# Output projection, MLP pipelining, step order and SBUF pool budget of a fused mLSTM and stick-breaking block

A Trainium2 kernel in Tile, reviewed for correctness before it was run.

## The reference

~~~python
import math
import jax, jax.numpy as jnp
from jax import lax
import numpy as np
D_MODEL = 1024
BATCH = 1
SEQ = 512
DEPTH = 1
H_A = 8
DQK_A = D_MODEL // 16
DV_A = D_MODEL // 8
QK_A = H_A * DQK_A
V_A = H_A * DV_A
CHUNK = 64
CONV_K = 4
H_B = 8
HD_B = D_MODEL // 8
W_B = H_B * HD_B
QBLK = 128
D_FF = 4 * D_MODEL
EPS = 1e-6
IN_SIZES = (QK_A, QK_A, V_A, V_A, H_A, H_A, W_B, W_B, W_B, D_MODEL, D_MODEL)
IN_COLS = sum(IN_SIZES)
kernel_name = "hybrid_mlstm_stickbreaking_block"
def rms_norm(x, g):
    xf = x.astype(jnp.float32)
    y = xf * lax.rsqrt(jnp.mean(xf * xf, axis=-1, keepdims=True) + EPS)
    return (y * g.astype(jnp.float32)).astype(x.dtype)
def head_rms_norm(x, g):
    xf = x.astype(jnp.float32)
    y = xf * lax.rsqrt(jnp.mean(xf * xf, axis=-1, keepdims=True) + EPS)
    return y * g.astype(jnp.float32)
def causal_conv(x, w):
    S = x.shape[1]
    xp = jnp.pad(x, ((0, 0), (CONV_K - 1, 0), (0, 0)))
    y = xp[:, 0:S] * w[0]
    for j in range(1, CONV_K):
        y = y + xp[:, j:j + S] * w[j]
    return y
def mlstm_chunkwise(q, k, v, i_pre, f_pre):
    B, S, H, _ = q.shape
    NC = S // CHUNK
    to_chunks = lambda a: jnp.moveaxis(a.astype(jnp.float32).reshape(B, NC, CHUNK, H, -1), 3, 1)
    q = to_chunks(q)
    k = to_chunks(k) * (DQK_A ** -0.5)
    v = to_chunks(v)
    gate = lambda a: jnp.moveaxis(a.astype(jnp.float32).reshape(B, NC, CHUNK, H), 3, 1)
    logf = jax.nn.log_sigmoid(gate(f_pre))
    ig = gate(i_pre)
    b = jnp.cumsum(logf, axis=-1)
    b_last = b[..., -1]
    a = b_last[..., None] - b + ig
    m_loc = jnp.max(a, axis=-1)
    w = jnp.exp(a - m_loc[..., None])
    S_loc = jnp.einsum('bhcs,bhcsk,bhcsv->bhckv', w, k, v)
    n_loc = jnp.einsum('bhcs,bhcsk->bhck', w, k)
    def step(carry, inp):
        S_prev, n_prev, m_prev = carry
        S_l, n_l, m_l, bl = inp
        m_new = jnp.maximum(bl + m_prev, m_l)
        sp = jnp.exp(bl + m_prev - m_new)
        sl = jnp.exp(m_l - m_new)
        S_new = sp[..., None, None] * S_prev + sl[..., None, None] * S_l
        n_new = sp[..., None] * n_prev + sl[..., None] * n_l
        return (S_new, n_new, m_new), (S_prev, n_prev, m_prev)
    init = (jnp.zeros_like(S_loc[:, :, 0]), jnp.zeros_like(n_loc[:, :, 0]), jnp.zeros_like(m_loc[:, :, 0]))
    xs = (jnp.moveaxis(S_loc, 2, 0), jnp.moveaxis(n_loc, 2, 0), jnp.moveaxis(m_loc, 2, 0), jnp.moveaxis(b_last, 2, 0))
    _, (S0, n0, m0) = lax.scan(step, init, xs)
    S0 = jnp.moveaxis(S0, 0, 2)
    n0 = jnp.moveaxis(n0, 0, 2)
    m0 = jnp.moveaxis(m0, 0, 2)
    causal = jnp.tril(jnp.ones((CHUNK, CHUNK), dtype=bool))
    D = jnp.where(causal, b[..., :, None] - b[..., None, :] + ig[..., None, :], -jnp.inf)
    b_inter = b + m0[..., None]
    m_t = jnp.maximum(b_inter, jnp.max(D, axis=-1))
    P = jnp.exp(D - m_t[..., None]) * jnp.einsum('bhctk,bhcsk->bhcts', q, k)
    inter = jnp.exp(b_inter - m_t)
    num = jnp.einsum('bhcts,bhcsv->bhctv', P, v) + inter[..., None] * jnp.einsum('bhctk,bhckv->bhctv', q, S0)
    den = jnp.sum(P, axis=-1) + inter * jnp.einsum('bhctk,bhck->bhct', q, n0)
    h = num / jnp.maximum(jnp.abs(den), jnp.exp(-m_t))[..., None]
    return jnp.moveaxis(h, 1, 3).reshape(B, S, H, DV_A)
def stick_breaking(q, k, v):
    S = q.shape[1]
    scale = HD_B ** -0.5
    outs = []
    for blk in range(S // QBLK):
        t0, t1 = blk * QBLK, (blk + 1) * QBLK
        z = jnp.einsum('bqhd,bshd->bhqs', q[:, t0:t1], k[:, :t1]) * scale
        t_idx = t0 + jnp.arange(QBLK)
        s_idx = jnp.arange(t1)
        strict = s_idx[None, :] < t_idx[:, None]
        log_keep = jnp.where(strict, jax.nn.log_sigmoid(-z), 0.0)
        suffix = lax.cumsum(log_keep, axis=3, reverse=True) - log_keep
        A = jnp.where(strict, jnp.exp(jax.nn.log_sigmoid(z) + suffix), 0.0)
        outs.append(jnp.einsum('bhqs,bshd->bqhd', A, v[:, :t1]))
    return jnp.concatenate(outs, axis=1)
def setup_inputs(seed: int = 0) -> dict:
    key = jax.random.key(seed)
    ks = jax.random.split(key, 15)
    n = jax.random.normal
    f32 = jnp.float32
    x = n(ks[0], (BATCH, SEQ, D_MODEL), f32)
    norm_mix_g = 1.0 + 0.1 * n(ks[1], (DEPTH, D_MODEL), f32)
    w_in = n(ks[2], (DEPTH, D_MODEL, IN_COLS), f32) * D_MODEL ** -0.5
    b_if = jnp.concatenate([0.5 * n(ks[3], (DEPTH, H_A), f32),
                            3.0 + 0.5 * n(ks[4], (DEPTH, H_A), f32)], axis=-1)
    b_gate = 0.02 * n(ks[5], (DEPTH, 2 * D_MODEL), f32)
    conv_w = n(ks[6], (DEPTH, CONV_K, 2 * QK_A), f32) * CONV_K ** -0.5
    mlstm_norm_g = 1.0 + 0.1 * n(ks[7], (DEPTH, V_A), f32)
    sb_q_norm_g = 1.0 + 0.1 * n(ks[8], (DEPTH, HD_B), f32)
    sb_k_norm_g = 1.0 + 0.1 * n(ks[9], (DEPTH, HD_B), f32)
    w_out = n(ks[10], (DEPTH, D_MODEL, D_MODEL), f32) * D_MODEL ** -0.5
    norm_mlp_g = 1.0 + 0.1 * n(ks[11], (DEPTH, D_MODEL), f32)
    w_up = n(ks[12], (DEPTH, D_MODEL, D_FF), f32) * D_MODEL ** -0.5
    w_down = n(ks[13], (DEPTH, D_FF, D_MODEL), f32) * D_FF ** -0.5
    return {"x": x, "norm_mix_g": norm_mix_g, "w_in": w_in, "b_if": b_if, "b_gate": b_gate,
            "conv_w": conv_w, "mlstm_norm_g": mlstm_norm_g, "sb_q_norm_g": sb_q_norm_g,
            "sb_k_norm_g": sb_k_norm_g, "w_out": w_out, "norm_mlp_g": norm_mlp_g,
            "w_up": w_up, "w_down": w_down}
def reference(x, norm_mix_g, w_in, b_if, b_gate, conv_w, mlstm_norm_g, sb_q_norm_g, sb_k_norm_g,
              w_out, norm_mlp_g, w_up, w_down):
    B, S, _ = x.shape
    split_idx = np.cumsum(IN_SIZES)[:-1].tolist()
    for l in range(DEPTH):
        h = rms_norm(x, norm_mix_g[l])
        p = h @ w_in[l]
        q_a, k_a, v_a, o_a, i_a, f_a, q_b, k_b, v_b, g_a, g_b = jnp.split(p, split_idx, axis=-1)
        qk_a = jax.nn.silu(causal_conv(jnp.concatenate([q_a, k_a], axis=-1), conv_w[l]))
        q_a, k_a = qk_a[..., :QK_A], qk_a[..., QK_A:]
        i_pre = i_a.astype(jnp.float32) + b_if[l, :H_A].astype(jnp.float32)
        f_pre = f_a.astype(jnp.float32) + b_if[l, H_A:].astype(jnp.float32)
        h_a = mlstm_chunkwise(q_a.reshape(B, S, H_A, DQK_A), k_a.reshape(B, S, H_A, DQK_A),
                              v_a.reshape(B, S, H_A, DV_A), i_pre, f_pre)
        h_a = head_rms_norm(h_a, mlstm_norm_g[l].reshape(H_A, DV_A)).reshape(B, S, V_A)
        y_a = jax.nn.sigmoid(o_a.astype(jnp.float32)) * h_a
        qn = head_rms_norm(q_b.reshape(B, S, H_B, HD_B), sb_q_norm_g[l])
        kn = head_rms_norm(k_b.reshape(B, S, H_B, HD_B), sb_k_norm_g[l])
        y_b = stick_breaking(qn, kn, v_b.reshape(B, S, H_B, HD_B).astype(jnp.float32)).reshape(B, S, W_B)
        gates = jax.nn.sigmoid(jnp.concatenate([g_a, g_b], axis=-1).astype(jnp.float32)
                               + b_gate[l].astype(jnp.float32))
        y = gates[..., :D_MODEL] * y_a + gates[..., D_MODEL:] * y_b
        x = x + y.astype(x.dtype) @ w_out[l]
        h2 = rms_norm(x, norm_mlp_g[l])
        x = x + jnp.square(jax.nn.relu(h2 @ w_up[l])) @ w_down[l]
    return x
_drawn_inputs = setup_inputs
def setup_inputs(seed=0):
    import zlib
    import numpy as np
    out = dict(_drawn_inputs(seed))
    spreads = {}
    factors = {'b_gate': 8.0, 'sb_q_norm_g': 3.372, 'sb_k_norm_g': 3.151}
    for name, (base, spread) in spreads.items():
        noise = np.random.default_rng([zlib.crc32(name.encode()), seed]).standard_normal(out[name].shape)
        drawn = base * np.exp(spread * noise) if base else spread * noise
        out[name] = __import__('jax').numpy.asarray(drawn.astype(out[name].dtype))
    for name, factor in factors.items():
        out[name] = (out[name] * factor).astype(out[name].dtype)
    return out
~~~

## The kernel before

This version passed the check below.

~~~python
from contextlib import ExitStack
import concourse.bass as bass
import concourse.tile as tile
from concourse import mybir
from concourse.masks import make_identity
from concourse._compat import with_exitstack
F32 = mybir.dt.float32
F32R = mybir.dt.float32r
AF = mybir.ActivationFunctionType
ALU = mybir.AluOpType
AX = mybir.AxisListType
PSUM = bass.MemoryType.PSUM
DRAM = bass.MemoryType.DRAM
P = 128
S = 512
D = 1024
NT = S // P
NK = D // P
EPS = 1e-6
BIG = float(2.0 ** 100)
SEG = ((0, 0, 512), (1, 512, 384), (3, 896, 128), (2, 1024, 256))
OFF = {j: o for j, o, _ in SEG}
LIN = 1280
AHEAD = 1500
AHEAD2 = 100
URGENT = 4000
NWARM = 5
HT = 256
PRODUCTS = {1: ("A11", "X", "B11", "x"), 2: ("A12", "Z", "B21", "x"), 5: ("S1", "X", "B12", "z"),
            3: ("S4", "Y", "B22", "z"), 6: ("S2", "X", "B22", "y"), 7: ("S3", "Y", "B12", "y"),
            4: ("A22", "X", "B21", "y")}
ORDER_W = (1, 2, 5, 3, 6, 7, 4)
TARGET = {2: ((0, 0), 1), 5: ((1, 1), 1), 3: ((0, 1), 1), 6: ((0, 1), -1), 7: ((1, 1), -1), 4: ((1, 0), 1)}
SIGN_1 = {(0, 1): -1, (1, 1): -1, (1, 0): 1}
ROWS = {"A11": (0, 0), "A12": (0, 1), "A22": (1, 1), "S1": (1, 1), "S4": (0, 1), "S2": (0, 0), "S3": (1, 0)}
DONE = {2: (0, 0), 6: (0, 1), 7: (1, 1), 4: (1, 0)}
C_QA, C_KA, C_VA, C_OA, C_I, C_F = 0, 512, 1024, 2048, 3072, 3080
C_QB, C_KB, C_VB, C_GA, C_GB = 3088, 4112, 5136, 6160, 7184
ORDER = ("qka0 r0 r1 qka1 r2 r3 qkb0 m0 r4 m1 m2 r5 m3 r6 n0 va1 T0 m4 m5 qkb1 vb0 r7 m6 oa0 s0 m7 T1 s1 ga0 "
         "n4 s2 s3 qkb2 T2 qkb3 vb1 oa1 T3 s4 s5 gb0 s6 s7 ga1 gb1").split()
@with_exitstack
def block_kernel(ctx: ExitStack, tc: tile.TileContext, x, norm_mix_g, w_in, b_if, b_gate, conv_w, mlstm_norm_g,
                 sb_q_norm_g, sb_k_norm_g, w_out, norm_mlp_g, w_up, w_down, out):
    nc = tc.nc
    act, dve, pool, pe = nc.scalar, nc.vector, nc.gpsimd, nc.tensor
    cst = ctx.enter_context(tc.tile_pool(name="cst", bufs=1))
    big = ctx.enter_context(tc.tile_pool(name="big", bufs=1))
    wp = ctx.enter_context(tc.tile_pool(name="wp", bufs=4))
    r4 = ctx.enter_context(tc.tile_pool(name="r4", bufs=12))
    sm = ctx.enter_context(tc.tile_pool(name="sm", bufs=2))
    ps_proj = ctx.enter_context(tc.tile_pool(name="ps_proj", bufs=4, space=PSUM))
    ps_a = ctx.enter_context(tc.tile_pool(name="ps_a", bufs=4, space=PSUM))
    dram = ctx.enter_context(tc.tile_pool(name="dram", bufs=1, space=DRAM))
    def f5(name):
        return at.tile([P, LIN], F32, tag="f5", name=name, bufs=3)
    def bank(name):
        return ps_a.tile([P, S], F32, tag="pa", name=name)
    def half_square(name):
        b = [bank(f"{name}{i}") for i in range(3)]
        return [(b[0], 0, 512), (b[1], 512, 512), (b[2], 1024, 256)]
    def part(banks, o, n):
        b, c, _ = banks[o // S]
        return b[:, o - c:o - c + n]
    def r5(name):
        return at.tile([P, LIN], F32R, tag="r5", name=name, bufs=4)
    def t2(tag, bufs, name):
        return at.tile([P, S], F32, tag=tag, name=name, bufs=bufs)
    last = {}
    def stage(k2, srcs, name, ahead=None, pool_raw=None):
        with tc.high_priority(offset=AHEAD if ahead is None else ahead):
            raw = (pool_raw or wp).tile([P, 2, 512], F32, tag="raw", name=f"raw_{name}{k2}",
                                        bufs=2)
            for c, ap in srcs:
                n = ap.shape[-1]
                last["load"] = nc.sync.dma_start(out=raw[:, :, c:c + n],
                                                 in_=ap.rearrange("(kk p) n -> p kk n", p=P)).ins
            hi = wp.tile([P, 2, 512], F32R, tag="whi", name=f"whi_{name}{k2}")
            lo = wp.tile([P, 2, 512], F32R, tag="wlo", name=f"wlo_{name}{k2}")
            act.copy(hi, raw)
            dve.tensor_sub(lo, raw, hi.bitcast(F32))
        return hi, lo
    def mm3(o, ah, al, bh, bl, start, stop, **kw):
        pe.matmul(o, ah, bh, start=start, stop=False, **kw)
        pe.matmul(o, ah, bl, start=False, stop=False, **kw)
        pe.matmul(o, al, bh, start=False, stop=stop, **kw)
    def chunk(name, src, transposed, lhs=None, staged=None, evac=None, gen=False):
        acc = []
        def one(o, k, wh, wl):
            kk, sl = k % 2, slice(o * P, (o + 1) * P)
            st, sp = k == 0, k == NK - 1
            if transposed:
                mm3(acc[o], wh[:, kk, sl], wl[:, kk, sl], hT[0][:, k, :], hT[1][:, k, :], st, sp)
            else:
                ah, al = (hT[0][:, k, sl], hT[1][:, k, sl]) if lhs is None else lhs(k, sl)
                mm3(acc[o], ah, al, wh[:, kk, :], wl[:, kk, :], st, sp)
        def new(o):
            acc.append(ps_proj.tile([P, S], F32, tag="pp", name=f"pp_{name}{o}"))
        if evac is not None:
            w = staged or [stage(k2, src(k2), name) for k2 in range(4)]
            def each():
                for o in range(4):
                    new(o)
                    for k in range(NK):
                        one(o, k, *w[k // 2])
                    evac(o, acc[o])
                    yield
            if gen:
                return each()
            list(each())
        else:
            for o in range(4):
                new(o)
            for k2 in range(4):
                w = stage(k2, src(k2), name)
                for k in (2 * k2, 2 * k2 + 1):
                    for o in range(4):
                        one(o, k, *w)
        return acc
    def in_cols(*parts):
        def src(k2):
            c, got = 0, []
            for c0, n in parts:
                got.append((c, w_in[0, k2 * 256:(k2 + 1) * 256, c0:c0 + n]))
                c += n
            return got
        return src
    def rows2(w, r0, c0):
        return lambda k2: [(0, w[0, r0 + k2 * 256:r0 + (k2 + 1) * 256, c0:c0 + 512])]
    def split(dst, val):
        act.copy(dst[:, 0, :], val)
        return dve.tensor_sub(dst[:, 1, :], val, dst[:, 0, :].bitcast(F32)).ins
    first = ExitStack()
    xp = first.enter_context(tc.tile_pool(name="xp", bufs=1))
    cv = first.enter_context(tc.tile_pool(name="cv", bufs=1))
    tc.keep_in_program_order(act.preload_act_table_set("sqrt_and_others"))
    warm = xp.tile([P, S], F32R, name="warm")
    dve.memset(warm[:, :].bitcast(F32), 0.0)
    gx = xp.tile([1, D], F32, name="gx")
    nc.sync.dma_start(out=gx, in_=norm_mix_g[0:1, :])
    xs, va0_src, va0_w = [], in_cols((C_VA, 512)), []
    eps = cst.tile([P, 1], F32, name="eps")
    pool.memset(eps, EPS)
    one1 = xp.tile([1, P], F32, name="one1")
    pool.memset(one1, 1.0)
    ident = cst.tile([P, P], F32, name="ident")
    make_identity(nc, ident)
    NV = 66
    vec_r = xp.tile([NV, P], F32, name="vec_r")
    for r0, n, ap in ((0, 8, mlstm_norm_g[0].rearrange("(k p) -> k p", p=P)),
                      (8, 16, b_gate[0].rearrange("(k p) -> k p", p=P)),
                      (24, 32, conv_w[0].rearrange("j (k p) -> (j k) p", p=P)),
                      (56, 1, sb_q_norm_g), (57, 1, sb_k_norm_g),
                      (58, 8, norm_mlp_g[0].rearrange("(k p) -> k p", p=P))):
        nc.gpsimd.dma_start(out=vec_r[r0:r0 + n, :], in_=ap)
    bif = cst.tile([64, 1], F32, name="bif")
    nc.gpsimd.dma_start(out=bif[0:8, :], in_=b_if[0, 0:8].rearrange("(p o) -> p o", o=1))
    nc.gpsimd.dma_start(out=bif[32:40, :], in_=b_if[0, 8:16].rearrange("(p o) -> p o", o=1))
    vec = cst.tile([P, NV], F32, name="vec")
    def col(i):
        return vec[:, i:i + 1]
    pw = bank("pw")
    for i in range(NWARM):
        pe.matmul(pw, warm[:, :P], warm, start=True, stop=True)
    gps = [ps_proj.tile([P, S], F32, tag="pp", name=f"gps{i}") for i in range(2)]
    for i in range(2):
        pe.matmul(gps[i], one1, gx[:, i * S:(i + 1) * S], start=True, stop=True)
    hT = [big.tile([P, NK, S], F32R, tag=f"hT{i}", name=f"hT{i}") for i in range(2)]
    for t in range(NT):
        xt = xp.tile([P, D], F32, name=f"x_{t}")
        nc.sync.dma_start(out=xt, in_=x[0, t * P:(t + 1) * P, :])
        xs.append(xt)
        va0_w.append(stage(t, va0_src(t), "va0", 0, xp if t < 2 else None))
    def norm_rows(t):
        jk = xp.tile([P, D], F32, tag="nx", name=f"jk{t}", bufs=3)
        r = sm.tile([P, 1], F32, tag="r1", name=f"r{t}")
        act.activation(jk, xs[t], AF.Square, accum_out=r)
        act.activation(r, r, AF.Sqrt, scale=1.0 / D, bias=eps)
        dve.reciprocal(r, r)
        xn = xp.tile([P, D], F32, tag="nx", name=f"xn{t}", bufs=3)
        for g in range(2):
            c = slice(g * S, (g + 1) * S)
            dve.scalar_tensor_tensor(xn[:, c], xs[t][:, c], r, gps[g], ALU.mult, ALU.mult)
            pt = bank(f"pt{t}{g}")
            for i in range(4):
                k = 4 * g + i
                pe.transpose(pt[:, i * P:(i + 1) * P], xn[:, k * P:(k + 1) * P], ident)
            p3 = pt[:, :].rearrange("p (k n) -> p k n", k=4)
            hi = hT[0][:, 4 * g:4 * g + 4, t * P:(t + 1) * P]
            act.copy(hi, p3)
            dve.tensor_sub(hT[1][:, 4 * g:4 * g + 4, t * P:(t + 1) * P], p3, hi.bitcast(F32))
    zer8 = cst.tile([8, 1], F32, name="zer8")
    pool.memset(zer8, 0.0)
    def gate_weights():
        wg = r4.tile([P, 2, S], F32R, tag="r4", name="wg")[:, :, :].rearrange("p w (k n) -> p (w k) n", k=4)
        pool.memset(wg.bitcast(F32), 0.0)
        for i in range(2):
            w, c = wr[:, :, 8 * i:8 * i + 8], slice(32 * i, 32 * i + 8)
            dve.tensor_copy(wg[:, :, c], w)
            dve.tensor_sub(wg[:, :, 64 + 32 * i:72 + 32 * i], w, wg[:, :, c].bitcast(F32))
        return wg
    def gates(wg):
        pg = bank("pg")
        for k in range(NK):
            for i in range(2):
                pe.matmul(pg, wg[:, k, :], hT[i][:, k, :], start=(k + i == 0), stop=(k + i == NK))
        ir = cv.tile([8, S], F32, name="ir")
        fr = cv.tile([8, S], F32, name="fr")
        for d, p0 in ((ir, 0), (fr, 32)):
            dve.tensor_scalar_add(d, pg[p0:p0 + 8, :], bif[p0:p0 + 8, :])
            dve.tensor_add(d, pg[p0 + 64:p0 + 72, :], d)
        tc.keep_in_program_order(act.preload_act_table_set("natural_log_exp_and_others"))
        e = cv.tile([8, S], F32, name="ge")
        act.activation(e, fr, AF.Abs)
        act.activation(e, e, AF.Exp, scale=-1.0)
        act.activation(e, e, AF.Ln, bias=1.0)
        lf = cv.tile([8, S], F32, name="lf")
        dve.scalar_tensor_tensor(lf, fr, 0.0, e, ALU.min, ALU.subtract)
        m = cv.tile([8, S], F32, name="m")
        dve.tensor_tensor_scan(m, lf, ir, 0.0, ALU.add, ALU.max)
        cr = cv.tile([8, LIN], F32, name="cr")
        cm = cv.tile([8, LIN], F32, name="cm")
        pc = bank("pc")
        ci = cv.tile([8, S], F32, name="ci")
        for j, o, n in SEG:
            t0 = P * j
            dve.tensor_tensor_scan(cr[:, o:o + n], lf[:, t0:], zer8[:, 0:1].to_broadcast([8, n]), 0.0,
                                   ALU.add, ALU.min)
            dve.tensor_sub(cm[:, o:o + n], cr[:, o:o + n], m[:, t0:])
        rows = dram.tile([8, LIN], F32, name="rows")
        nc.gpsimd.dma_start(out=rows, in_=cm)
        for j, o, n in SEG:
            t0 = P * j
            dve.tensor_sub(ci[:, t0:t0 + P], ir[:, t0:t0 + P], cr[:, o:o + P])
            pe.transpose(pc[:, 8 * j:8 * j + 8], ci[:, t0:t0 + P], ident[:8, :8])
        cc = cst.tile([P, 4, 8], F32, name="cc")
        dve.tensor_copy(cc, pc[:, :32].rearrange("p (j h) -> p j h", j=4))
        em = cst.tile([8, S], F32, name="em")
        dve.tensor_scalar(em, m, -1.0, 41.0, ALU.mult, ALU.min)
        act.activation(em, em, AF.Exp)
        return cc, rows, em
    v0, v1 = [], []
    def v_evac(got, name):
        def evac(o, acc):
            v = r4.tile([P, 2, S], F32R, tag="r4", name=f"{name}{o}")
            split(v, acc)
            got.append(v)
        return evac
    norm_rows(0)
    norm_rows(1)
    wr = cv.tile([P, NK, 16], F32, name="wg_r")
    nc.sync.dma_start(out=wr, in_=w_in[0, :, C_I:C_I + 16].rearrange("(k p) n -> p k n", p=P))
    va0 = chunk("va0", None, False, staged=va0_w, evac=v_evac(v0, "va0"), gen=True)
    next(va0)
    norm_rows(2)
    next(va0)
    norm_rows(3)
    wg = gate_weights()
    next(va0)
    cc, rows, em = gates(wg)
    next(va0)
    pv = bank("pv")
    pe.transpose(pv[:, :NV], vec_r, ident[:NV, :NV])
    dve.tensor_copy(vec, pv[:, :NV])
    dve.tensor_scalar_mul(vec[:, 56:57], vec[:, 56:57], float(P) ** -0.5)
    first.close()
    oh = cst.tile([P, 8, 8], F32, name="oh")
    pool.memset(oh, 0.0)
    for h in range(8):
        pool.memset(oh[:, h, h:h + 1], 1.0)
    oh_r = cst.tile([P, 8, 8], F32R, name="oh_r")
    pool.tensor_copy(oh_r, oh)
    def qka(i):
        accs = chunk(f"qka{i}", in_cols((C_QA + 256 * i, 256), (C_KA + 256 * i, 256)), True)
        with tc.high_priority(offset=AHEAD):
            xc = [t2("nat", 4, f"xc{i}{o}") for o in range(4)]
            for o, a in enumerate(accs):
                act.copy(xc[o], a)
        y = [t2("sy", 5, f"cy{i}{o}") for o in range(4)]
        for j in range(4):
            for o in range(4):
                w = col(24 + (0, 4)[o // 2] + 2 * i + o % 2 + 8 * (3 - j))
                if j == 0:
                    dve.tensor_scalar_mul(y[o], xc[o], w)
                else:
                    dve.scalar_tensor_tensor(y[o][:, j:], xc[o][:, :S - j], w, y[o][:, j:], ALU.mult, ALU.add)
        for o in range(4):
            last_sig = act.activation(xc[o], y[o], AF.Sigmoid).ins
        for o in range(4):
            dve.tensor_mul(y[o], y[o], xc[o])
        qh, ql, kk = [], [], []
        for o in range(2):
            q = r4.tile([P, 2, S], F32R, tag="r4", name=f"qh{i}{o}")
            k = r4.tile([P, 2, S], F32R, tag="r4", name=f"kk{i}{o}")
            l = r4.tile([P, 2, S], F32R, tag="r4", name=f"ql{i}{o}")
            for w, (a, b) in enumerate(((L, H), (H, L))):
                act.copy(q[a, w, :], y[o][a, :])
                dve.tensor_copy(q[b, w, :], y[o][a, :])
                pool.memset(l[b, w, :].bitcast(F32), 0.0)
                dve.tensor_sub(l[a, w, :], y[o][a, :], q[a, w, :].bitcast(F32))
                act.copy(k[a, w, :], y[2 + o][a, :])
                dve.tensor_sub(k[b, w, :], y[2 + o][a, :], k[a, w, :].bitcast(F32))
            qh.append(q)
            ql.append(l)
            kk.append(k)
        return qh, ql, kk, last_sig
    L, H = slice(0, 64), slice(64, P)
    yq = [big.tile([P, 4, S], F32, tag=f"ya{c}", name=f"yq{c}") for c in range(2)]
    ya = [yq[h // 4][:, h % 4, :] for h in range(8)]
    def decay(h, after=None):
        rb = f5(f"rb{h}")
        nc.gpsimd.dma_start(out=rb, in_=rows[h:h + 1, :].partition_broadcast(P))
        for j, o, n in SEG:
            pool.affine_select(out=rb[:, o:o + P], in_=rb[:, o:o + P], pattern=[[1, P]], compare_op=ALU.is_ge,
                               fill=-BIG, base=0, channel_multiplier=-1)
        with ExitStack() as es:
            if after is not None:
                es.enter_context(tc.issue_after(after))
            for j, o, n in SEG:
                act.activation(rb[:, o:o + n], rb[:, o:o + n], AF.Exp, bias=cc[:, j, h:h + 1])
        return rb
    def mlstm_head(h, qk, v, rb):
        qh, ql, kk, _ = qk
        pr, i = h // 2 % 2, h % 2
        z = half_square(f"za{h}_")
        for j, o, n in SEG:
            jl = slice(j * P, (j + 1) * P)
            pe.matmul(part(z, o, n), kk[pr][:, i, jl], qh[pr][:, i, j * P:], start=(j != 3), stop=False,
                      skip_group_check=True)
            pe.matmul(part(z, o, n), kk[pr][:, i, jl], ql[pr][:, i, j * P:], start=False, stop=True,
                      skip_group_check=True)
        ph, pl = r5(f"ph{h}"), r5(f"pl{h}")
        for b, c, n in z:
            e = slice(c, c + n)
            dve.scalar_tensor_tensor(rb[:, e], b[:, :n], 0.125, rb[:, e], ALU.mult, ALU.mult)
        for e in (slice(0, 512), slice(512, LIN)):
            act.copy(ph[:, e], rb[:, e])
            dve.tensor_sub(pl[:, e], rb[:, e], ph[:, e].bitcast(F32))
        s = t2("sy", 5, f"s{h}")
        pool.tensor_copy(s[:, :P], rb[:, :P])
        pool.tensor_tensor(s[:, P:], rb[:, P:S], rb[:, OFF[1]:OFF[1] + 384], ALU.add)
        pool.tensor_tensor(s[:, 256:], s[:, 256:], rb[:, OFF[2]:OFF[2] + 256], ALU.add)
        pool.tensor_tensor(s[:, 384:], s[:, 384:], rb[:, OFF[3]:OFF[3] + 128], ALU.add)
        pn = bank(f"pn{h}")
        c = slice((h % 4) * P, (h % 4 + 1) * P)
        for j, o, n in sorted(SEG):
            mm3(pn[:, j * P:], v[j][:, 0, c], v[j][:, 1, c], ph[:, o:o + n], pl[:, o:o + n], j == 0, j == 3,
                skip_group_check=True)
        act.copy(ya[h], pn)
        return s
    def mlstm_norm(h0, ssum):
        pd = bank(f"pd{h0}")
        for i in range(4):
            t = r5(f"dh{h0 + i}")[:, :D].rearrange("p (w n) -> p w n", w=2)
            split(t, ssum[i])
            for w in range(2):
                pe.matmul(pd[:8, :], oh_r[:, h0 + i, :], t[:, w, :], start=(i + w == 0), stop=(i + w == 4))
        dd = at.tile([8, S], F32, tag="dd", name=f"dd{h0}", bufs=1)
        act.activation(dd, pd[:8, :], AF.Abs)
        dve.tensor_max(dd, dd, em)
        dve.scalar_tensor_tensor(dd, dd, EPS, dd, ALU.mult, ALU.mult)
        pq = bank(f"pq{h0}")
        for i in range(4):
            sq = t2("jk", 1, f"sq{h0 + i}")
            act.activation(sq, ya[h0 + i], AF.Square)
            t = r5(f"sh{h0 + i}")[:, :D].rearrange("p (w n) -> p w n", w=2)
            split(t, sq)
            for w in range(2):
                pe.matmul(pq[:8, :], oh_r[:, h0 + i, :], t[:, w, :], start=(i + w == 0), stop=(i + w == 4))
        dve.scalar_tensor_tensor(dd, pq[:8, :], 1.0 / P, dd, ALU.mult, ALU.add)
        dve.tensor_scalar_max(dd, dd, float(2.0 ** -116))
        act.activation(dd, dd, AF.Sqrt)
        dve.reciprocal(dd, dd)
        rr = dram.tile([8, S], F32, name=f"rr{h0}")
        nc.sync.dma_start(out=rr, in_=dd)
        for i in range(4):
            rt = t2("g", 2, f"rt{h0 + i}")
            nc.sync.dma_start(out=rt, in_=rr[h0 + i:h0 + i + 1, :].partition_broadcast(P))
            dve.scalar_tensor_tensor(ya[h0 + i], ya[h0 + i], col(h0 + i), rt, ALU.mult, ALU.mult)
    def qkb(p):
        acc = chunk(f"qkb{p}", in_cols((C_QB + 256 * p, 256), (C_KB + 256 * p, 256)), False)
        nat, r = [], sm.tile([P, 4, 4], F32, tag="ssq", name=f"ssq{p}")
        for t in range(NT):
            n = t2("nat", 4, f"nat{p}{t}")
            with tc.high_priority(offset=AHEAD):
                dve.tensor_copy(n, acc[t])
            jk = t2("jk", 1, f"njk{p}{t}")
            act.activation(jk, n, AF.Square)
            dve.tensor_reduce(r[:, t, :], jk[:, :].rearrange("p (s d) -> p s d", s=4), AX.X, ALU.add)
            nat.append(n)
        act.activation(r, r, AF.Sqrt, scale=1.0 / P, bias=eps)
        dve.reciprocal(r, r)
        for t in range(NT):
            n3 = nat[t][:, :].rearrange("p (s d) -> p s d", s=4)
            dve.tensor_tensor(n3, n3, r[:, t, :].unsqueeze(2).to_broadcast([P, 4, P]), ALU.mult)
        return nat
    def sb_transpose(nat, s, g, name):
        pt = bank(f"pt_{name}")
        for t in range(NT):
            pe.transpose(pt[:, t * P:(t + 1) * P], nat[t][:, s * P:(s + 1) * P], ident)
        q = r4.tile([P, 2, S], F32R, tag="r4", name=name)
        act.activation(q[:, 0, :], pt, AF.Copy, scale=col(g))
        dve.scalar_tensor_tensor(q[:, 1, :], pt, col(g), q[:, 0, :].bitcast(F32), ALU.mult, ALU.subtract)
        return q
    def pair_T(nat, p):
        return [[sb_transpose(nat, 2 * w + i, 56 + w, f"{'qk'[w]}T{2 * p + i}") for w in range(2)] for i in range(2)]
    def sb_head(h, q, k, v):
        z = half_square(f"zb{h}_")
        for j, o, n in SEG:
            il = slice((3 - j) * P, (4 - j) * P)
            mm3(part(z, o, n), q[:, 0, il], q[:, 1, il], k[:, 0, :n], k[:, 1, :n], j != 3, True,
                skip_group_check=True)
        b, r = f5(f"b{h}"), f5(f"r{h}")
        for zz, c, n in z:
            act.activation(r[:, c:c + n], zz[:, :n], AF.Sigmoid, scale=-1.0)
            act.activation(b[:, c:c + n], zz[:, :n], AF.Sigmoid)
        for j, o, n in SEG:
            d = slice(o + n - P, o + n)
            pool.affine_select(out=b[:, d], in_=b[:, d], pattern=[[-1, P]], compare_op=ALU.is_gt, fill=0.0, base=0,
                               channel_multiplier=1)
        for j, o, n in SEG:
            kr = r[:, o:o + n][:, ::-1]
            dve.tensor_tensor_scan(kr, kr, msk[:, S - n:][:, ::-1], 1.0, ALU.mult, ALU.max)
        dve.tensor_mul(b[:, :LIN - 1], b[:, :LIN - 1], r[:, 1:LIN])
        zt = half_square(f"zt{h}_")
        for j, o, n in SEG:
            for i in range(j, 4):
                oi = OFF[3 - i] + P * j
                pe.transpose(part(zt, o + P * (i - j), P), b[:, oi:oi + P], ident)
        ah, al = r5(f"ah{h}"), r5(f"al{h}")
        for zz, c, n in zt:
            e = slice(c, c + n)
            act.copy(ah[:, e], zz[:, :n])
            dve.tensor_sub(al[:, e], zz[:, :n], ah[:, e].bitcast(F32))
        po = bank(f"po{h}")
        c = slice((h % 4) * P, (h % 4 + 1) * P)
        for j, o, n in sorted(SEG):
            mm3(po[:, j * P:], v[j][:, 0, c], v[j][:, 1, c], ah[:, o:o + n], al[:, o:o + n], j == 0, j == 3,
                skip_group_check=True)
        yb = t2("sy", 5, f"yb{h}")
        act.copy(yb, po)
        return yb
    def v_chunk(name, c0, got):
        ev = v_evac(got, name)
        accs = chunk(name, in_cols((c0, 512)), False)
        with tc.high_priority(offset=AHEAD2):
            for o, a in enumerate(accs):
                ev(o, a)
        return got
    def gate(name, c0, bias0, use, single=False):
        def evac(o, a):
            g = t2("g", 2, f"g_{name}{o}")
            if bias0 is None:
                act.activation(g, a, AF.Sigmoid)
            else:
                act.activation(g, a, AF.Sigmoid, bias=col(bias0 + o))
            use(o, g)
        for o, a in enumerate(chunk(name, in_cols((c0, 512)), True, evac=evac if single else None)):
            if not single:
                evac(o, a)
    def a_gate(i, name, c0, bias0):
        gate(f"{name}{i}", c0 + 512 * i, None if bias0 is None else bias0 + 4 * i,
             lambda o, g: dve.tensor_mul(ya[4 * i + o], ya[4 * i + o], g))
    def b_gate_(i, yb):
        if i == 0:
            Y["A11"] = r4_pair("yA11")
        else:
            for n in list(ROWS)[1:]:
                Y[n] = r4_pair(f"y{n}")
        def use(o, g):
            h = 4 * i + o
            with tc.high_priority(offset=URGENT * i):
                dve.tensor_mul(g, g, yb[o])
                dve.tensor_add(ya[h], ya[h], g)
                if i:
                    sl = slice(o, o + 1)
                    rows_split(Y, "A12", y_quad, sl)
                    rows_split(Y, "A22", y_quad, sl)
                    rows_rest(Y, y_quad, sl)
        gate(f"gb{i}", C_GB + 512 * i, 16 + 4 * i, use, single=i == 1)
        if i == 0:
            rows_split(Y, "A11", y_quad, slice(0, 4))
    def y_quad(r, c):
        return yq[c][:, :, r * HT:(r + 1) * HT]
    def r4_pair(name):
        return tuple(r4.tile([P, 4, HT], F32R, tag="r4", name=f"{name}{w}") for w in "hl")
    def rows_split(A, name, q, sl):
        (hi, lo), val = A[name], q(*ROWS[name])[:, sl, :]
        act.copy(hi[:, sl], val)
        dve.tensor_sub(lo[:, sl], val, hi[:, sl].bitcast(F32))
    def rows_rest(A, q, sl):
        a11, a12, a21, a22 = (q(r, c)[:, sl, :] for r in range(2) for c in range(2))
        dve.tensor_sub(a22, a21, a22)
        rows_split(A, "S1", q, sl)
        dve.tensor_sub(a21, a11, a21)
        dve.tensor_sub(a11, a22, a11)
        dve.tensor_add(a12, a12, a11)
        for n in ("S4", "S2", "S3"):
            rows_split(A, n, q, sl)
    late = ExitStack()
    at = late.enter_context(tc.tile_pool(name="at", bufs=1))
    msk = at.tile([P, S], F32, name="msk")
    pool.memset(msk, 0.0)
    pool.memset(msk[:, 384:], 1.0)
    pool.affine_select(out=msk[:, 384:], in_=msk[:, 384:], pattern=[[1, P]], compare_op=ALU.is_ge, fill=0.0, base=0,
                       channel_multiplier=-1)
    Y, yb, vb = {}, [None] * 8, [[], []]
    got = {}
    def step(n):
        kind, i = n[:-1], int(n[-1])
        if kind == "qka":
            got[n] = qka(i)
        elif kind == "r":
            got[n] = decay(i, got["qka1"][3] if i > 2 else None)
        elif kind == "m":
            got[n] = mlstm_head(i, got[f"qka{i // 4}"], (v0, v1)[i // 4], got[f"r{i}"])
        elif kind == "n":
            mlstm_norm(i, [got[f"m{h}"] for h in range(i, i + 4)])
        elif kind == "va":
            v_chunk("va1", C_VA + 512, v1)
        elif kind == "vb":
            v_chunk(n, C_VB + 512 * i, vb[i])
        elif kind == "qkb":
            got[n] = qkb(i)
        elif kind == "T":
            got[n] = pair_T(got[f"qkb{i}"], i)
        elif kind == "s":
            yb[i] = sb_head(i, *got[f"T{i // 2}"][i % 2], vb[i // 4])
        elif kind == "oa":
            a_gate(i, "oa", C_OA, None)
        elif kind == "ga":
            a_gate(i, "ga", C_GA, 8)
        else:
            b_gate_(i, yb[4 * i:4 * i + 4])
    for n in ORDER:
        step(n)
    late.close()
    mp = ctx.enter_context(tc.tile_pool(name="mp", bufs=1))
    acc_t = [mp.tile([P, D], F32, name=f"acc{t}") for t in range(NT)]
    for t in range(NT):
        nc.gpsimd.dma_start(out=acc_t[t], in_=x[0, t * P:(t + 1) * P, :])
    h2a = [big.tile([P, 4, 4, HT], F32R, tag=f"hT{i}", name=f"h2{i}") for i in range(2)]
    H2 = {n: (h2a[i // 2][:, 2 * (i % 2)], h2a[i // 2][:, 2 * (i % 2) + 1]) if i < 4 else
          tuple(mp.tile([P, 4, HT], F32R, name=f"h2{n}{w}") for w in "hl") for i, n in enumerate(ROWS)}
    def weights(w, r0, c0):
        def src(q, j):
            r, c = int(q[1]) - 1, int(q[2]) - 1
            return w[0, r0 + r * S + j * 256:r0 + r * S + (j + 1) * 256, c0 + c * S:c0 + (c + 1) * S].rearrange(
                "(kk p) n -> p kk n", p=P)
        return src
    def wino(name, src, A, rows, emit, small, psum, first_load=None):
        buf, sums = {}, {}
        with ExitStack() as es:
            es.enter_context(tc.high_priority(offset=AHEAD))
            if first_load is not None:
                es.enter_context(tc.issue_after(first_load))
            for b, n in (("X", "B11"), ("Z", "B21"), ("Y", "B22")):
                for j in range(2):
                    pool_, tag, bufs = (wp, "raw", 2) if b == small else (mp, "rawd", 6)
                    buf[b, j] = pool_.tile([P, 2, S], F32, tag=tag, name=f"raw_{b}{name}{j}", bufs=bufs)
                    last["load"] = nc.sync.dma_start(out=buf[b, j], in_=src(n, j)).ins
        def parts(n, t):
            hi = wp.tile([P, 2, S], F32R, tag="whi", name=f"whi_{n}")
            lo = wp.tile([P, 2, S], F32R, tag="wlo", name=f"wlo_{n}")
            act.copy(hi, t)
            dve.tensor_sub(lo, t, hi.bitcast(F32))
            return hi, lo
        for n in ORDER_W:
            a, b, more, to = PRODUCTS[n]
            with tc.high_priority(offset=AHEAD):
                if n > 3:
                    for j in range(2):
                        pool.dma_start(out=buf[b, j], in_=src(more, j), accum_op=ALU.add)
                w = [parts(f"p{n}{name}{j}", buf[b, j]) for j in range(2)]
            start = to not in sums
            if start:
                sums[to] = [psum(f"{to}{name}{t}") for t in range(2)]
            hi_a, lo_a = A[a]
            for t in range(2):
                for p in range(4):
                    (hi, lo), kk = w[p // 2], p % 2
                    if rows:
                        sl = slice(t * P, (t + 1) * P)
                        mm3(sums[to][t], hi_a[:, p, sl], lo_a[:, p, sl], hi[:, kk, :], lo[:, kk, :],
                            start and p == 0, p == 3, skip_group_check=True)
                    else:
                        for o in range(2):
                            sl = slice((2 * t + o) * P, (2 * t + o + 1) * P)
                            mm3(sums[to][t][:, o * HT:(o + 1) * HT], hi[:, kk, sl], lo[:, kk, sl], hi_a[:, p, :],
                                lo_a[:, p, :], start and p == 0 and o == 0, p == 3, skip_group_check=True)
            for t in range(2):
                with tc.high_priority(offset=URGENT):
                    emit(n, t, sums[to][t])
            yield n
    def pp(name):
        return ps_proj.tile([P, S], F32, tag="pp", name=f"pp_{name}")
    def quad(r, c, t):
        return acc_t[2 * r + t][:, c * S:(c + 1) * S]
    s1 = [mp.tile([P, S], F32, name=f"s1{t}") for t in range(2)]
    def add(o, val, sign):
        (dve.tensor_add if sign > 0 else dve.tensor_sub)(o, o, val)
    def wo_emit(n, t, p):
        if n == 1:
            act.copy(s1[t], p)
            for q, sign in SIGN_1.items():
                add(quad(*q, t), s1[t], sign)
        else:
            q, sign = TARGET[n]
            add(quad(*q, t), p, sign)
            if n in DONE:
                tt, c = 2 * q[0] + t, q[1]
                act.activation(xh[tt][:, c * S:(c + 1) * S], quad(*q, t), AF.Square, accum_out=ssq[:, tt, c:c + 1])
    xh = [mp.tile([P, D], F32, tag="xh", name=f"xh{t}", bufs=2) for t in range(NT)]
    ssq = mp.tile([P, NT, 2], F32, name="ssq")
    hq = [big.tile([P, 4, S], F32, tag=f"ya{c}", name=f"hq{c}") for c in range(2)]
    def h_quad(r, c):
        return hq[c][:, :, r * HT:(r + 1) * HT]
    def h2_rows(r):
        for t in (2 * r, 2 * r + 1):
            ss = sm.tile([P, 1], F32, tag="r1", name=f"ss{t}")
            dve.tensor_add(ss, ssq[:, t, 0:1], ssq[:, t, 1:2])
            act.activation(ss, ss, AF.Sqrt, scale=1.0 / D, bias=eps)
            dve.reciprocal(ss, ss)
            dve.tensor_scalar_mul(xh[t], acc_t[t], ss)
        for c in range(2):
            for b in range(2):
                pt = bank(f"p2_{r}{c}{b}")
                for t in range(2):
                    for o in range(2):
                        k = 4 * c + 2 * b + o
                        pe.transpose(pt[:, (2 * o + t) * P:(2 * o + t + 1) * P], xh[2 * r + t][:, k * P:(k + 1) * P],
                                     ident)
                for o in range(2):
                    k = 4 * c + 2 * b + o
                    act.activation(h_quad(r, c)[:, 2 * b + o, :], pt[:, o * HT:(o + 1) * HT], AF.Copy,
                                   scale=col(58 + k))
                sl = slice(2 * b, 2 * b + 2)
                if r == 0:
                    rows_split(H2, f"A1{c + 1}", h_quad, sl)
                elif c == 1:
                    rows_split(H2, "A22", h_quad, sl)
                    rows_rest(H2, h_quad, sl)
    for n in wino("wo", weights(w_out, 0, 0), Y, True, wo_emit, "X", pp):
        if n == 6:
            with tc.high_priority(offset=URGENT):
                h2_rows(0)
    wo_load = last["load"]
    with tc.high_priority(offset=URGENT):
        h2_rows(1)
    def up(g):
        uq = [big.tile([P, 4, S], F32, tag=f"ya{c}", name=f"uq{g}{c}") for c in range(2)]
        U = {n: r4_pair(f"u{n}{g}") for n in ROWS}
        def q(r, c):
            return uq[c][:, :, r * HT:(r + 1) * HT]
        def emit(n, t, p):
            part_ = slice(2 * t, 2 * t + 2)
            p = p[:, :].rearrange("p (o n) -> p o n", o=2)
            def h(r, c):
                return q(r, c)[:, part_, :]
            if n == 1:
                act.copy(h(1, 0), p)
            elif n == 2:
                act.activation(h(0, 0), p, AF.Relu)
            elif n == 5:
                dve.tensor_sub(h(1, 1), p, h(1, 0))
            elif n == 3:
                dve.tensor_sub(h(0, 1), p, h(1, 0))
            elif n == 6:
                dve.tensor_sub(h(0, 1), h(0, 1), p)
            elif n == 7:
                dve.tensor_sub(h(1, 1), h(1, 1), p)
            else:
                dve.tensor_add(h(1, 0), h(1, 0), p)
            if n in DONE:
                r, c = DONE[n]
                if n != 2:
                    dve.tensor_scalar_max(h(r, c), h(r, c), 0.0)
                act.activation(h(r, c), h(r, c), AF.Square)
                if n != 4:
                    rows_split(U, f"A{r + 1}{c + 1}", q, part_)
                else:
                    rows_rest(U, q, part_)
        for _ in wino(f"up{g}", weights(w_up, 0, g * D), H2, False, emit, "Z", pp, wo_load if g == 0 else None):
            pass
        return U
    def down(g, U):
        left = [TARGET[n][0] for n in ORDER_W if n != 1]
        def emit(n, t, p):
            if n == 1:
                if g == 0:
                    act.copy(s1[t], p)
                else:
                    add(s1[t], p, 1)
                if g == 3:
                    for q, sign in SIGN_1.items():
                        add(quad(*q, t), s1[t], sign)
                return
            q, sign = TARGET[n]
            if t == 0:
                left.pop(0)
            add(quad(*q, t), p, sign)
            if g == 3 and q not in left:
                r0, c0 = (2 * q[0] + t) * P, q[1] * S
                nc.sync.dma_start(out=out[0, r0:r0 + P, c0:c0 + S], in_=quad(*q, t))
        for _ in wino(f"dn{g}", weights(w_down, g * D, 0), U, True, emit, "Z", bank):
            pass
    for g in range(4):
        down(g, up(g))
_INS = ["x", "norm_mix_g", "w_in", "b_if", "b_gate", "conv_w", "mlstm_norm_g", "sb_q_norm_g", "sb_k_norm_g",
        "w_out", "norm_mlp_g", "w_up", "w_down"]
_OUTS = [((1, 512, 1024), "float32")]
def kernel(**inputs):
    import numpy as _np
    import concourse.bacc as _bacc
    import concourse.tile as _tile
    from concourse import mybir as _mybir
    from concourse.bass_utils import run_bass_kernel_spmd as _run
    nc = _bacc.Bacc("TRN2", target_bir_lowering=False, num_devices=1, dynamic_dma_scratch_size=4096)
    arrays, args = {}, []
    for name in _INS:
        a = _np.ascontiguousarray(inputs[name])
        arrays[f"in_{name}_dram"] = a
        args.append(nc.dram_tensor(f"in_{name}_dram", a.shape, _mybir.dt.from_np(a.dtype), kind="ExternalInput").ap())
    for i, (shape, dtype) in enumerate(_OUTS):
        dt = _mybir.dt.from_np(_np.dtype(dtype))
        args.append(nc.dram_tensor(f"out_{i}_dram", shape, dt, kind="ExternalOutput").ap())
    with _tile.TileContext(nc, schedule_with_timeline_sim=True) as tc:
        block_kernel(tc, *args)
    r = _run(nc, [arrays], core_ids=[0])
    return r.results[0]["out_0_dram"]
~~~

## The change

The output projection becomes a plain three-term split matmul over eight per-head `y` tiles, replacing the seven-product scheme, so each head's result is ready as soon as its gate is done. The MLP generators are interleaved: each product of `down(g)` is followed by one product of `up(g + 1)`, which keeps TensorE fed while the other half evacuates. To allow this, the first product of `up` moves to its own `s1u` tiles, the streamed weights and `xh` share a nine-slot ring, and the late attention steps are reordered.

~~~diff
--- before.py
+++ after.py
@@ -36,9 +36,9 @@
 DONE = {2: (0, 0), 6: (0, 1), 7: (1, 1), 4: (1, 0)}
 C_QA, C_KA, C_VA, C_OA, C_I, C_F = 0, 512, 1024, 2048, 3072, 3080
 C_QB, C_KB, C_VB, C_GA, C_GB = 3088, 4112, 5136, 6160, 7184
 ORDER = ("qka0 r0 r1 qka1 r2 r3 qkb0 m0 r4 m1 m2 r5 m3 r6 n0 va1 T0 m4 m5 qkb1 vb0 r7 m6 oa0 s0 m7 T1 s1 ga0 "
-         "n4 s2 s3 qkb2 T2 qkb3 vb1 oa1 T3 s4 s5 gb0 s6 s7 ga1 gb1").split()
+         "n4 s2 s3 qkb2 T2 oa1 qkb3 T3 gb0 vb1 ga1 s4 s5 s6 s7 gb1").split()
 @with_exitstack
 def block_kernel(ctx: ExitStack, tc: tile.TileContext, x, norm_mix_g, w_in, b_if, b_gate, conv_w, mlstm_norm_g,
                  sb_q_norm_g, sb_k_norm_g, w_out, norm_mlp_g, w_up, w_down, out):
     nc = tc.nc
@@ -445,43 +445,28 @@
         with tc.high_priority(offset=AHEAD2):
             for o, a in enumerate(accs):
                 ev(o, a)
         return got
-    def gate(name, c0, bias0, use, single=False):
-        def evac(o, a):
+    def gate(name, c0, bias0, use):
+        for o, a in enumerate(chunk(name, in_cols((c0, 512)), True)):
             g = t2("g", 2, f"g_{name}{o}")
             if bias0 is None:
                 act.activation(g, a, AF.Sigmoid)
             else:
                 act.activation(g, a, AF.Sigmoid, bias=col(bias0 + o))
             use(o, g)
-        for o, a in enumerate(chunk(name, in_cols((c0, 512)), True, evac=evac if single else None)):
-            if not single:
-                evac(o, a)
     def a_gate(i, name, c0, bias0):
         gate(f"{name}{i}", c0 + 512 * i, None if bias0 is None else bias0 + 4 * i,
              lambda o, g: dve.tensor_mul(ya[4 * i + o], ya[4 * i + o], g))
     def b_gate_(i, yb):
-        if i == 0:
-            Y["A11"] = r4_pair("yA11")
-        else:
-            for n in list(ROWS)[1:]:
-                Y[n] = r4_pair(f"y{n}")
         def use(o, g):
             h = 4 * i + o
-            with tc.high_priority(offset=URGENT * i):
-                dve.tensor_mul(g, g, yb[o])
-                dve.tensor_add(ya[h], ya[h], g)
-                if i:
-                    sl = slice(o, o + 1)
-                    rows_split(Y, "A12", y_quad, sl)
-                    rows_split(Y, "A22", y_quad, sl)
-                    rows_rest(Y, y_quad, sl)
-        gate(f"gb{i}", C_GB + 512 * i, 16 + 4 * i, use, single=i == 1)
-        if i == 0:
-            rows_split(Y, "A11", y_quad, slice(0, 4))
-    def y_quad(r, c):
-        return yq[c][:, :, r * HT:(r + 1) * HT]
+            dve.tensor_mul(g, g, yb[o])
+            dve.tensor_add(ya[h], ya[h], g)
+            t = r4.tile([P, 2, S], F32R, tag="r4", name=f"y{h}")
+            split(t, ya[h])
+            y.append(t)
+        gate(f"gb{i}", C_GB + 512 * i, 16 + 4 * i, use)
     def r4_pair(name):
         return tuple(r4.tile([P, 4, HT], F32R, tag="r4", name=f"{name}{w}") for w in "hl")
     def rows_split(A, name, q, sl):
         (hi, lo), val = A[name], q(*ROWS[name])[:, sl, :]
@@ -502,9 +487,9 @@
     pool.memset(msk, 0.0)
     pool.memset(msk[:, 384:], 1.0)
     pool.affine_select(out=msk[:, 384:], in_=msk[:, 384:], pattern=[[1, P]], compare_op=ALU.is_ge, fill=0.0, base=0,
                        channel_multiplier=-1)
-    Y, yb, vb = {}, [None] * 8, [[], []]
+    y, yb, vb = [], [None] * 8, [[], []]
     got = {}
     def step(n):
         kind, i = n[:-1], int(n[-1])
         if kind == "qka":
@@ -533,9 +518,9 @@
             b_gate_(i, yb[4 * i:4 * i + 4])
     for n in ORDER:
         step(n)
     late.close()
-    mp = ctx.enter_context(tc.tile_pool(name="mp", bufs=1))
+    mp = ctx.enter_context(tc.tile_pool(name="mp", bufs=1, reuse_waits="tile"))
     acc_t = [mp.tile([P, D], F32, name=f"acc{t}") for t in range(NT)]
     for t in range(NT):
         nc.gpsimd.dma_start(out=acc_t[t], in_=x[0, t * P:(t + 1) * P, :])
     h2a = [big.tile([P, 4, 4, HT], F32R, tag=f"hT{i}", name=f"h2{i}") for i in range(2)]
@@ -546,17 +531,17 @@
             r, c = int(q[1]) - 1, int(q[2]) - 1
             return w[0, r0 + r * S + j * 256:r0 + r * S + (j + 1) * 256, c0 + c * S:c0 + (c + 1) * S].rearrange(
                 "(kk p) n -> p kk n", p=P)
         return src
-    def wino(name, src, A, rows, emit, small, psum, first_load=None):
+    def wino(name, src, A, rows, emit, psum, first_load=None):
         buf, sums = {}, {}
         with ExitStack() as es:
             es.enter_context(tc.high_priority(offset=AHEAD))
             if first_load is not None:
                 es.enter_context(tc.issue_after(first_load))
             for b, n in (("X", "B11"), ("Z", "B21"), ("Y", "B22")):
                 for j in range(2):
-                    pool_, tag, bufs = (wp, "raw", 2) if b == small else (mp, "rawd", 6)
+                    pool_, tag, bufs = (wp, "raw", 2) if b == "Z" else (mp, "rawd", 9)
                     buf[b, j] = pool_.tile([P, 2, S], F32, tag=tag, name=f"raw_{b}{name}{j}", bufs=bufs)
                     last["load"] = nc.sync.dma_start(out=buf[b, j], in_=src(n, j)).ins
         def parts(n, t):
             hi = wp.tile([P, 2, S], F32R, tag="whi", name=f"whi_{n}")
@@ -597,20 +582,17 @@
         return acc_t[2 * r + t][:, c * S:(c + 1) * S]
     s1 = [mp.tile([P, S], F32, name=f"s1{t}") for t in range(2)]
     def add(o, val, sign):
         (dve.tensor_add if sign > 0 else dve.tensor_sub)(o, o, val)
-    def wo_emit(n, t, p):
-        if n == 1:
-            act.copy(s1[t], p)
-            for q, sign in SIGN_1.items():
-                add(quad(*q, t), s1[t], sign)
-        else:
-            q, sign = TARGET[n]
-            add(quad(*q, t), p, sign)
-            if n in DONE:
-                tt, c = 2 * q[0] + t, q[1]
-                act.activation(xh[tt][:, c * S:(c + 1) * S], quad(*q, t), AF.Square, accum_out=ssq[:, tt, c:c + 1])
-    xh = [mp.tile([P, D], F32, tag="xh", name=f"xh{t}", bufs=2) for t in range(NT)]
+    def wo_chunk(half):
+        c = slice(half * S, (half + 1) * S)
+        def evac(t, a):
+            with tc.high_priority(offset=URGENT):
+                dve.tensor_add(acc_t[t][:, c], acc_t[t][:, c], a)
+                act.activation(xh[t][:, c], acc_t[t][:, c], AF.Square, accum_out=ssq[:, t, half:half + 1])
+        return chunk(f"wo{half}", lambda k2: [(0, w_out[0, k2 * 256:(k2 + 1) * 256, c])], False,
+                     lambda k, sl: (y[k][:, 0, sl], y[k][:, 1, sl]), evac=evac, gen=True)
+    xh = [mp.tile([P, D], F32, tag="rawd", name=f"xh{t}", bufs=9) for t in range(NT)]
     ssq = mp.tile([P, NT, 2], F32, name="ssq")
     hq = [big.tile([P, 4, S], F32, tag=f"ya{c}", name=f"hq{c}") for c in range(2)]
     def h_quad(r, c):
         return hq[c][:, :, r * HT:(r + 1) * HT]
@@ -638,15 +620,17 @@
                     rows_split(H2, f"A1{c + 1}", h_quad, sl)
                 elif c == 1:
                     rows_split(H2, "A22", h_quad, sl)
                     rows_rest(H2, h_quad, sl)
-    for n in wino("wo", weights(w_out, 0, 0), Y, True, wo_emit, "X", pp):
-        if n == 6:
+    list(wo_chunk(0))
+    for o, _ in enumerate(wo_chunk(1)):
+        if o == 1:
             with tc.high_priority(offset=URGENT):
                 h2_rows(0)
     wo_load = last["load"]
     with tc.high_priority(offset=URGENT):
         h2_rows(1)
+    s1u = [mp.tile([P, S], F32, name=f"s1u{t}") for t in range(2)]
     def up(g):
         uq = [big.tile([P, 4, S], F32, tag=f"ya{c}", name=f"uq{g}{c}") for c in range(2)]
         U = {n: r4_pair(f"u{n}{g}") for n in ROWS}
         def q(r, c):
@@ -655,22 +639,23 @@
             part_ = slice(2 * t, 2 * t + 2)
             p = p[:, :].rearrange("p (o n) -> p o n", o=2)
             def h(r, c):
                 return q(r, c)[:, part_, :]
+            first_ = s1u[t][:, :].rearrange("p (o n) -> p o n", o=2)
             if n == 1:
-                act.copy(h(1, 0), p)
+                act.copy(first_, p)
             elif n == 2:
                 act.activation(h(0, 0), p, AF.Relu)
             elif n == 5:
-                dve.tensor_sub(h(1, 1), p, h(1, 0))
+                dve.tensor_sub(h(1, 1), p, first_)
             elif n == 3:
-                dve.tensor_sub(h(0, 1), p, h(1, 0))
+                dve.tensor_sub(h(0, 1), p, first_)
             elif n == 6:
                 dve.tensor_sub(h(0, 1), h(0, 1), p)
             elif n == 7:
                 dve.tensor_sub(h(1, 1), h(1, 1), p)
             else:
-                dve.tensor_add(h(1, 0), h(1, 0), p)
+                dve.tensor_add(h(1, 0), first_, p)
             if n in DONE:
                 r, c = DONE[n]
                 if n != 2:
                     dve.tensor_scalar_max(h(r, c), h(r, c), 0.0)
@@ -678,11 +663,9 @@
                 if n != 4:
                     rows_split(U, f"A{r + 1}{c + 1}", q, part_)
                 else:
                     rows_rest(U, q, part_)
-        for _ in wino(f"up{g}", weights(w_up, 0, g * D), H2, False, emit, "Z", pp, wo_load if g == 0 else None):
-            pass
-        return U
+        return U, wino(f"up{g}", weights(w_up, 0, g * D), H2, False, emit, pp, wo_load if g == 0 else None)
     def down(g, U):
         left = [TARGET[n][0] for n in ORDER_W if n != 1]
         def emit(n, t, p):
             if n == 1:
@@ -700,12 +683,16 @@
             add(quad(*q, t), p, sign)
             if g == 3 and q not in left:
                 r0, c0 = (2 * q[0] + t) * P, q[1] * S
                 nc.sync.dma_start(out=out[0, r0:r0 + P, c0:c0 + S], in_=quad(*q, t))
-        for _ in wino(f"dn{g}", weights(w_down, g * D, 0), U, True, emit, "Z", bank):
-            pass
+        return wino(f"dn{g}", weights(w_down, g * D, 0), U, True, emit, bank)
+    U, each = up(0)
+    list(each)
     for g in range(4):
-        down(g, up(g))
+        each = down(g, U)
+        U, ahead = up(g + 1) if g < 3 else (None, iter(()))
+        for _ in each:
+            next(ahead, None)
 _INS = ["x", "norm_mix_g", "w_in", "b_if", "b_gate", "conv_w", "mlstm_norm_g", "sb_q_norm_g", "sb_k_norm_g",
         "w_out", "norm_mlp_g", "w_up", "w_down"]
 _OUTS = [((1, 512, 1024), "float32")]
 def kernel(**inputs):
~~~

## The check

The check is the build for the chip, then a run in the instruction-level simulator with its race detector on. The run must end, and the outputs must be finite and agree with the reference within bounds. The ways it can end:

A. it passes
B. a data race: two accesses to the same memory (SBUF, PSUM or DRAM) that nothing orders, a PSUM bank conflict among them
C. a semaphore race: a wait that different increments can meet, or an increment or clear that is not ordered with a wait and can change what the wait sees
D. deadlock or hang: instructions wait on each other for ever, whether the build finds the cycle, the simulator stops, or the run times out
E. NaN or inf turns up in an output or on the way
F. wrong values: finite, but they differ from the reference by more than the check allows
G. a read of memory that was never written or still holds another tile's data, or an access out of bounds
H. the build refuses the kernel: no space, an operand or instruction that the hardware rules do not allow, or a check of the builder such as low-precision accumulation
I. the chip stops the program with an error

## The review, before the run

**SBUF space (least trusted).** Bytes per partition, in the order in which the pools stack:
- `cst`: 3,584 with 32-byte padding (`em` 2,048, `ident` 512, `vec` 288, `oh` and `oh_r` 512, the rest 224).
- `big`: two `hT` tags of 16,384 and two `ya` tags of 8,192, giving 49,152.
- `wp`: `raw` 2 × 4,096, `whi` and `wlo` 4 × 4,096 each, giving 40,960.
- `r4`: 12 × 4,096 = 49,152.
- `sm`: 192.
- These live to the end and sum to 143,040.

`mp` before the change: `acc` 16,384, six H2 tiles 24,576, `rawd` 6 × 4,096, `xh` 2 × 4,096, `s1` 4,096, `ssq` 32. That is 77,856, for a total of 220,896.

`mp` after: `acc` 16,384, H2 24,576, `rawd` 9 × 4,096 = 36,864, `s1` 4,096, `s1u` 4,096, `ssq` 32. That is 86,048, for a total of 229,088.

The Trainium skill's "SBUF — State Buffer" page gives 224 KiB (229,376) active on trn2, less a per-partition DMA-descriptor carve-out that is 16 KiB by default. The build sets `dynamic_dma_scratch_size=4096`. Read as 4 KiB per partition, this leaves 225,280. The old kernel fits with 4,384 to spare, while the new one is 3,808 over. Eight `rawd` slots would have fitted. Nine fit only if the carve-out costs at most 288 bytes per partition. Closing `at` does not help, since `mp` already takes its place.

**r4 slots in the new step order.** When `vb1` is first written, T2 (4), T3 (4) and `y0..y3` (4) hold all 12 slots, and `y0..y3` stay until the projection.
- `sb_head` reads q and k only in the `z` matmuls, which need no v. The `z` of s4 therefore frees two slots for `vb1_0` and `vb1_1`.
- `po4` opens with j = 0, which needs only `v[0]`. It takes one `pa` bank and leaves three, exactly what the `z` of s5 needs. That frees two more slots for `vb1_2` and `vb1_3`.
- This is tight but not a cycle.
- `y4..y7` later take the slots of T3.

**r4 slots in the MLP.** U has 14 tiles for 12 slots, as before.
- `S3(g)` takes the pair of `A11(g)` after down product 1, and `A11(g+1)` takes that of `A12(g)` after down product 2.
- A12 and A22 of g+1 take those of S1 and S4. The last splits take those of S2, S3 and A22.
- Every release comes from a product earlier in code order, or from product 1 of the next `down`, which needs only A11. No cycle.

**Other rings.**
- `raw` has two slots. `Z` is read only in product 2, so the `Z` load of `up(g+1)` waits for down product 2, whose parts do not need it.
- `rawd` order is `xh` (4), then up0 (4), then down0. Nothing circular.
- `whi`/`wlo` hold two products, alternating down and up.
- PSUM is 4 + 4 banks. `down` uses `bank` and `up` uses `pp`, so interleaving adds no contention for slots.

**uq reuse.** `ya` has one buffer. `uq(g+1)` is first written at product 2, after the `S3(g)` splits can run. Product 1 goes to `s1u`, whose previous readers are earlier in code.

**Generators.** Both yield seven times, so `next(ahead, None)` drains `up`. No `yield` sits inside a priority context.

**Projection.** `y[k][:, 0, sl]` is [d, time], and the weight rows are `k2 * 256 + kk * 128 + p` with k = 2·k2 + kk. Layout and head order agree. `h2_rows(0)` runs at `o == 1`, after both halves of `ssq` for t = 0 and 1.

**Numerics.** `h(1, 1)`, `h(0, 1)` and `h(1, 0)` receive the same sums through `first_`. The plain projection is no less accurate.

**Races.** The framework orders tile accesses. `reuse_waits="tile"` is the one new ordering option. It should wait for the overlapping old tiles, but nothing shown defines it.

The space total is the one suspicion that no line closes.

A 0.33, B 0.03, C 0.01, D 0.06, E 0.01, F 0.03, G 0.02, H 0.50, I 0.01

Forecast: H.

## The result

The version was refused by the build.

~~~text
ValueError: Not enough space for pool "mp" with 84.03125 kb per partition, max_allocated=0 in MemoryType.SB. There was 80.15625 kb per partition left
  Pool allocated at kernel.py:522
  line 714, in kernel: block_kernel(tc, *args)
~~~

## The repair

A later version passed the same check. Against the failing version:

~~~diff
--- before.py
+++ after.py
@@ -540,7 +540,7 @@
                 es.enter_context(tc.issue_after(first_load))
             for b, n in (("X", "B11"), ("Z", "B21"), ("Y", "B22")):
                 for j in range(2):
-                    pool_, tag, bufs = (wp, "raw", 2) if b == "Z" else (mp, "rawd", 9)
+                    pool_, tag, bufs = (wp, "raw", 2) if b == "Z" else (mp, "rawd", 8)
                     buf[b, j] = pool_.tile([P, 2, S], F32, tag=tag, name=f"raw_{b}{name}{j}", bufs=bufs)
                     last["load"] = nc.sync.dma_start(out=buf[b, j], in_=src(n, j)).ins
         def parts(n, t):
@@ -591,7 +591,7 @@
                 act.activation(xh[t][:, c], acc_t[t][:, c], AF.Square, accum_out=ssq[:, t, half:half + 1])
         return chunk(f"wo{half}", lambda k2: [(0, w_out[0, k2 * 256:(k2 + 1) * 256, c])], False,
                      lambda k, sl: (y[k][:, 0, sl], y[k][:, 1, sl]), evac=evac, gen=True)
-    xh = [mp.tile([P, D], F32, tag="rawd", name=f"xh{t}", bufs=9) for t in range(NT)]
+    xh = [mp.tile([P, D], F32, tag="rawd", name=f"xh{t}", bufs=8) for t in range(NT)]
     ssq = mp.tile([P, NT, 2], F32, name="ssq")
     hq = [big.tile([P, 4, S], F32, tag=f"ya{c}", name=f"hq{c}") for c in range(2)]
     def h_quad(r, c):
~~~

## Which parts matter

Each of these was run through the same check:

- only the part of the repair at lines 543 to 543 (from `pool_, tag, bufs = (wp, "raw", 2) if b == "Z" else (mp, "rawd", 9)`) of the failing version: was refused by the build ("AssertionError: In a pool, same tags must have the same bufs, align_bytes and offset, but bufs 8 != 9 or align_bytes 32 != 32 or offset None != None for rawd /   line 714, in kernel: block_kernel(tc, *args) /   line 689, in block_kernel: list(each)")
- only the part of the repair at lines 594 to 594 (from `xh = [mp.tile([P, D], F32, tag="rawd", name=f"xh{t}", bufs=9) for t in`) of the failing version: was refused by the build ("AssertionError: In a pool, same tags must have the same bufs, align_bytes and offset, but bufs 9 != 8 or align_bytes 32 != 32 or offset None != None for rawd /   line 714, in kernel: block_kernel(tc, *args) /   line 689, in block_kernel: list(each)")

## Why

The fault is the size of pool `mp`, set by these lines together:
- `pool_, tag, bufs = (wp, "raw", 2) if b == "Z" else (mp, "rawd", 9)`
- `xh = [mp.tile([P, D], F32, tag="rawd", name=f"xh{t}", bufs=9) for t in range(NT)]`
- `s1u = [mp.tile([P, S], F32, name=f"s1u{t}") for t in range(2)]`

A `rawd` slot holds 1,024 fp32 values per partition, which is 4,096 bytes. This is true of both users: `[P, 2, S]` for a weight block and `[P, D]` for `xh`.

The pool per partition after the change:
- `acc_t`: 4 × 4,096 = 16,384.
- The six H2 tiles that lie in `mp`: 6 × 4,096 = 24,576.
- `rawd`: 9 × 4,096 = 36,864.
- `s1` and `s1u`: 4,096 each.
- `ssq`: 32.

The sum is 86,048 bytes, which is exactly the message's 84.03125 kb. The message leaves 80.15625 kb, or 82,080 bytes, to the pool. The request is 3,968 bytes too large.

Against the version that passed, `rawd` grew by three slots (12,288), the separate two-slot `xh` tag went away (8,192), and `s1u` was added (4,096). The net growth is 8,192 bytes. The old pool, 77,856 bytes, would have had 4,224 bytes spare under the same limit.

The old attention pool `at` is not the cause. `late.close()` stands before the line that opens `mp`, while `cst`, `big`, `wp`, `r4` and `sm` stay open to the end.

The repair sets both `bufs` values to 8. That takes 4,096 bytes off, leaving 81,952 bytes (80.03125 kb). It fits with 128 bytes to spare. The demand itself falls below the limit, so this is a cure and no check is silenced.

Both edited lines are needed. They name one tag in one pool, and slots of a tag are shared. Either edit alone was refused with "same tags must have the same bufs", as 8 against 9 or 9 against 8. Those two refusals are a different check, raised when `list(each)` runs the generator of `up(0)` and reaches its first `rawd` tile. They show that the two lines must agree; they do not measure space.

The repair leaves everything else in the change alone: the new `ORDER`, the plain projection, the interleaved generators, `s1u` and `reuse_waits="tile"`. The repaired version passed with all of them, so none of them is at fault in itself. `s1u` does add bytes to the sum, and dropping or shrinking another tile of 4 KiB might also have made the pool fit (not run).

Two points stay open. The pools that stay open to the end count to 143,040 bytes by their declarations. With 4,096 bytes of DMA scratch out of 229,376 they would leave 82,240, which is 160 more than the tool reports. Nothing shown says where those 160 bytes go. What the ninth slot would have gained in time is not shown either.

## On a chip

No program came out of the build, so nothing reached a chip. The limit is a real one: the Trainium skill's "SBUF — State Buffer" page gives 224 KiB active per partition on trn2 and a part reserved for DMA descriptors. Which bytes an oversized layout would have overwritten is not shown.

## The review in hindsight

The review chose H and named the place. The deciding step was the sum "That is 86,048", which is the tool's 84.03125 kb to the byte, with the resulting total of 229,088 set against "Read as 4 KiB per partition, this leaves 225,280". It also said "Eight `rawd` slots would have fitted", and eight is what the repair uses.

Its overrun of 3,808 bytes is 160 short of the tool's 3,968. The gap lies outside `mp` and does not change the verdict.

It left the scratch reading open and gave A 0.33. By its own count the earlier kernel, which passed, used 220,896 bytes. A 16 KiB carve-out leaves only 212,992, so that default was already excluded. Nine slots needed a carve-out of at most 288 bytes, while the kernel asks for `dynamic_dma_scratch_size=4096`. Counted per partition, as the page's table counts the carve-out, that request refuses nine slots; counted as a total over 128 partitions it would be 32 bytes and nine would fit. The table favoured the first reading, but nothing shown before the run stated the unit. The tool's figure settles it: 229,376 less 143,040 less 82,080 is 4,256, which is 4,096 and the unexplained 160.

The long walks through `r4`, `rawd` and PSUM slots found no cycle. The repaired version, which keeps the same order and has one `rawd` slot fewer, passed.

## What to carry to other kernels

When a change adds slots to a tag or adds a tile, sum every pool open at that moment, per partition, and set the sum against the active size less the DMA scratch that the build asks for. Treat a result within a few hundred bytes of the limit as undecided: here the builder had 160 bytes less than this sum gives. A version that passed gives a second bound: its own total shows how large the reserve can be at most. When two `tile()` calls share a tag in one pool, change their `bufs` together, since the builder refuses differing values.
